# A change to a kernel

A Trainium2 kernel in raw Bass. Each change is traced through the code before it is run; then its result is given, and at the end why.

## The inputs

From the reference program:

~~~python
D_MODEL = 1024
BATCH = 1
SEQ = 256
DEPTH = 2
CTX_LEN = 256
GRID_W = 64
N_HEADS = 8
HEAD_DIM = 64
V_DIM = 2 * HEAD_DIM
QK_W = N_HEADS * 2 * HEAD_DIM
ATTN_WIDTH = N_HEADS * V_DIM
N_FGROUPS = 4
FGROUP_DIM = 128
FOURIER_WIDTH = N_FGROUPS * FGROUP_DIM
F_OFF = 2 * QK_W + ATTN_WIDTH
G_OFF = F_OFF + FOURIER_WIDTH
IN_WIDTH = G_OFF + 2 * D_MODEL
D_FF = 2816
AXIS_DIM = HEAD_DIM // 2
ROPE_BASE = 10000.0
Q_BLOCK = 128
N_MOD = 9
EPS = 1e-6
DEPTH_2 = 1
HEAD_DIM_A = 64
WIDTH_A = D_MODEL // 2
N_HEADS_A = WIDTH_A // HEAD_DIM_A
HEAD_DIM_B = 64
WIDTH_B = D_MODEL // 2
N_HEADS_B = WIDTH_B // HEAD_DIM_B
CONV_K = 5
CHUNK = 64
N_DIR = 2
N_GROUPS = 4
EXPERTS_PER_GROUP = 8
N_EXPERTS = N_GROUPS * EXPERTS_PER_GROUP
TOP_K = 2
D_EXPERT = D_MODEL // 4
N_MOD_2 = 6
NEG_INF = -1e30
SPLIT_WIDTHS = (3 * WIDTH_A, WIDTH_A, 2 * N_DIR * N_HEADS_A,
                2 * WIDTH_B, WIDTH_B, WIDTH_B, 2 * N_DIR * N_HEADS_B, 2 * D_MODEL)
D_IN = sum(SPLIT_WIDTHS)
def setup_inputs(seed=0):
    out = dict(first_inputs(seed))
    for name, value in second_inputs(seed + 1).items():
        if name != "x":
            out[name + "_2"] = value
    return out
def setup_inputs(seed=0):
    import zlib
    import numpy as np
    out = dict(_drawn_inputs(seed))
    spreads = {}
    factors = {'b_mod': 3.855,
     'b_gate': 8.0,
     'lam_params': 3.078,
     'subln_g': 2.938,
     'ada_b_2': 4.746,
     'norm_mix_g_2': 8.0,
     'norm_ffn_g_2': 8.0,
     'gdn_norm_g_2': 8.0,
     'mlstm_i_bias_2': 64.0,
     'mlstm_f_bias_2': 3.054,
     'mlstm_norm_g_2': 64.0,
     'final_norm_g_2': 8.107}
    for name, (base, spread) in spreads.items():
        noise = np.random.default_rng([zlib.crc32(name.encode()), seed]).standard_normal(out[name].shape)
        drawn = base * np.exp(spread * noise) if base else spread * noise
        out[name] = __import__('jax').numpy.asarray(drawn.astype(out[name].dtype))
    for name, factor in factors.items():
        out[name] = (out[name] * factor).astype(out[name].dtype)
    return out
~~~

## The kernel

This version passes the check below. Parts that the changes do not touch are left out, as marked.

~~~python
import itertools
import math
from contextlib import ExitStack
import numpy as np
import concourse.bass as bass
from concourse import mybir
ALU = mybir.AluOpType
ACT = mybir.ActivationFunctionType
AX = mybir.AxisListType
F32 = mybir.dt.float32
F32R = mybir.dt.float32r
D = 1024
# ... lines 13 to 30 left out
C3 = {"tri": (0, 128), "iota": (128, 512), "pick": (640, 256), "g8": (896, 8), "g4": (904, 4), "jcol": (908, 4),
      "jrow": (912, 16), "erow": (928, 32), "pcol": (960, 1), "crow": (961, 7)}
# ... lines 33 to 106 left out
    def inc(self, *event, by=1):
        self.n += by
        if event:
            self.mark(*event)
        return self.sem, by
# ... lines 112 to 131 left out
def ffn_units(l, f):
    out = []
    for half in range(2):
        c = 0
        for m in (1, 1, 2, 2, 2, 2, 1) if (l, f, half) == (0, 0, 0) else (2, 2, 2, 2, 2, 1):
            load = ("fin", l, f, half * 11 + c, m)
            for q in range(m):
                for x in range(2):
                    out.append((("in", l, f, half, c + q, x), load, (q, x), (q, x) == (0, 0), (q, x) == (m - 1, 1)))
            c += m
        for j2 in range(4):
            load = ("fout", l, f, half, j2)
            for q in range(2):
                for part in range(2):
                    out.append((("out", l, f, half, 2 * j2 + q, part), load, (q, part), (q, part) == (0, 0),
                                (q, part) == (1, 1)))
    return out
def mix_units(l, kind):
    out = []
    if kind == "in":
        loads = [("win", l, c * 512, 512) for c in (2, 3, 0, 1)] + [("winv", l, 2048 + c * 512, 512) for c in range(2)] \
            + [("win", l, 3072, 512)]
        for load in loads:
            for q in range(4):
                out.append(((kind, l, len(out)), load, q, q == 0, q == 3))
        return out
    def unit(load, q, n):
        out.append(((kind, l, len(out)), load, q, q == 0, q == n - 1))
    for j in range(8):
        unit(("wgate", l, 1, j // 4), j % 4, 4)
        unit(("wfour", l), j, 8)
    for j in range(8):
        unit(("wgate", l, 0, j // 4), j % 4, 4)
        unit(("wattn", l, j // 4), j % 4, 4)
    for j in range(8):
        unit(("wo", l, j // 4), j % 4, 4)
    return out
GATE_F, FOUR, GATE_L, ATTN, LAST = [lambda j, o=o, d=d: o + d * j for o, d in ((0, 2), (1, 2), (16, 2), (17, 2), (32, 1))]
GATE_A, GATE_B = 4160, 5184
# ... lines 171 to 177 stand in the diff
def slots_of(p):
    kind, n = QUADS[p]
    return range(4 * n, 4 * n + 4) if kind == "first" else range(MAIN + 4 * n, MAIN + 4 * n + 4)
def expert_loads():
    out = []
    for g in range(FOURS // 2):
        quads = (2 * g, 2 * g + 1)
        out += [("eup", n, h) for h in range(2) for p in quads for n in slots_of(p)]
        out += [("edn", n, 0) for p in quads for n in slots_of(p)]
    return out
WIDTH = {"wmodk": 4096, "wmod": 4096, "ada": 4096, "fout": 2816, "win": 4096, "winv": 4096, "wgate": 4096, "wo": 4096, "wfour": 4096, "wattn": 4096,
         "win2": 4096, "gates2": 2048, "br2": 4096, "wout2": 4096, "router": 288}
def width(load):
    return 2048 * load[4] if load[0] == "fin" else WIDTH[load[0]]
def load_order():
    out = [("wmodk", ch) for ch in FIRST_CHUNKS[0:2]]
    def feeder(units, ahead):
        units = list(units)
        def get():
            while units and get.n < get.i + ahead + 1:
                u = units.pop(0)
                get.n += 1
                if u[3]:
                    out.append(u[1])
            get.i += 1
        get.i = get.n = 0
        return get
    def ffn(l, f):
        get = feeder(ffn_units(l, f), AHEAD["ffn"])
        mods = ModSteps(MODS[l, f])
        def fill(n):
            out.extend(load for load, c, q, first, last in mods.take(n) if first)
        for half in range(2):
            for p in range(11):
                get()
                if (l, f, half, p) == (0, 0, 0, 0):
                    out.insert(len(out) - 1, ("wmodk", FIRST_CHUNKS[2]))
                    out.append(("wmodk", FIRST_CHUNKS[3]))
# ... lines 216 to 240 left out
    out.append(("gates2",))
    out.extend(("win2", o, 512) for o in (512, 0, 1024, 1536, 2080, 2592, 3104, 3616, GATE_B, GATE_B + 512, GATE_A))
    out.extend([("br2", 0), ("win2", GATE_A + 512, 512), ("br2", 1), ("wout2", 0), ("wout2", 1)])
    out.append(("router",))
    return out
def interleave(gens, window, apart=0):
    gens, live, turns = iter(gens), [], apart
    while True:
        turns += 1
        while len(live) < window and (turns > apart or not live):
# ... lines 251 to 254 left out
            live.append(g)
# ... lines 256 to 264 left out
def program(nc, ws, cols_d, c0_d, c1_d, c2_d, c3_d, eup_d, edn_d, out_d, known):
    with ExitStack() as ctx:
# ... lines 267 to 286 left out
        unit_full = [tally(f"unit{i}_full") for i in range(UNITS)]
# ... lines 288 to 294 left out
        extra_full = [tally(f"extra{i}_full") for i in range(UNITS)]
        masks = tally("pool_masks")
        mirrored = tally("pool_mirrored")
        X = sb("X", [128, 8, 512])
# ... lines 299 to 301 left out
        BIG = sb("BIG", [128, 24576])
        CA = sb("CA", [128, 2048])
# ... lines 304 to 312 left out
        RS = sb("RS", [128, 512])
# ... lines 314 to 328 left out
        def big(n, *shape):
            a = BIG[:, off[0]:off[0] + n]
# ... lines 331 to 342 left out
        def over(name, word, shape):
            return nc.alloc_sbuf_tensor_at(name, shape, F32R, offset=arena + 4 * word)
        UH, UL = over("UH", 4096, [128, 8, 512]), over("UL", 8192, [128, 8, 512])
        HH, HL = over("HH", 12288, [128, 11, 512]), over("HL", 17920, [128, 11, 512])
        FS = [(over(f"fh{i}", o, [128, 1024]), over(f"fl{i}", o + 1024, [128, 1024]))
              for i, o in enumerate((23552, 25600, 0, 2048))]
        MGH, MGLA, MGLB = over("MGH", 16384, [128, 8, 512]), over("MGLA", 20480, [128, 6, 512]), over("MGLB", 27648, [128, 2, 512])
# ... lines 350 to 404 left out
        def low_parts(e, sp, new=None):
            for n in sp.to_make() if new is None else new:
# ... lines 407 to 409 left out
                e.tensor_tensor(lv, raw_tile(sp.units[n]), hv.bitcast(F32), ALU.subtract).then_inc(*low_done.inc("low", event))
# ... lines 411 to 419 left out
        cb_rows = [CA[:, 0:1024], CA[:, 1024:2048], BIG[:, 23552:24576]]
        sel = st[:, 58:60]
        mod_banks = {}
        Z = [BIG[:, 13824 + 512 * i:14336 + 512 * i] for i in range(4)]
        SCP = BIG[:, 10240:10496].rearrange("p (k c) -> p k c", c=32)
        first_squares = [BIG[:, 512 * k:512 * k + 512] for k in range(8)]
# ... lines 426 to 441 left out
        def dve_mods(e, mods, n, l, f):
            for load, c, q, first, last in mods.take(n):
# ... lines 444 to 452 left out
                if last:
# ... lines 454 to 460 left out
                    else:
                        v = M[:, load[1], :, 4 * ch:4 * ch + 4]
                        e.tensor_tensor(v, v, col(f"bmod{load[1]}", 4 * ch, 4).unsqueeze(1).to_broadcast([128, 2, 4]),
# ... lines 464 to 509 left out
        def act_begin(e):
# ... lines 511 to 518 left out
            for k in range(8):
                e.activation(first_squares[k], X[:, k, :], ACT.Square).then_inc(*act.inc("square", "load", k))
# ... lines 521 to 541 left out
        def dve_begin(e):
# ... lines 543 to 545 left out
            e.tensor_reduce(sel, ident.rearrange("p (g c) -> p c g", g=4)[:, 0:2, :], AX.X, ALU.add).then_inc(*dve.inc())
# ... lines 547 to 549 left out
        def dve_first_norm(e, name, segs, gain, scale, sp):
            def scaled(k):
# ... lines 552 to 556 left out
                e.tensor_tensor(u[:, :], X[:, k, :], NB[:, :], ALU.mult).then_inc(*dve.inc("scaled", name, k))
            def low(k):
# ... lines 559 to 571 left out
            for k in range(2):
                low_parts(e, sp, sp.next_one())
                low(k)
            low(2)
            low(3)
# ... lines 577 to 587 left out
            for k in range(4, 8):
                low(k)
        root, rinv = st[:, 48:52], st[:, 52:56]
        u_tiles = Ring([BIG[:, 8192 + 512 * i:8704 + 512 * i] for i in range(4)], book, known, "u tiles")
        def act_square(e, prev, k, T, gain=None, x=None):
            x = X[:, k, :] if x is None else x
            if k == 0:
                q = RS
# ... lines 596 to 607 left out
        def dve_square_sum(e, prev, k, T):
# ... lines 609 to 613 left out
            e.tensor_tensor(RS[:, 0:T], RS[:, 0:T], rot.of("square sum", prev, k)[:, 0:T], ALU.add).then_inc(
                *dve.inc("square sum", prev, k))
        def pe_stats(e, prev, T, nb_free):
# ... lines 617 to 619 left out
            for t in range(T // 128):
                e.matmul(NB[:, t:t + 1], RS[:, t * 128:t * 128 + 128], ones[:, 0:1], start=t == 0, stop=False,
# ... lines 622 to 627 left out
        def pe_means(e, prev, T, nb_free):
            e.wait_ge(*at("scaled", nb_free, 7))
            e.wait_ge(*at("square sum", prev, 6))
            e.matmul(NB[:, 0:T], ones, RS[:, 0:T], start=True, stop=False, skip_group_check=True)
# ... lines 632 to 640 left out
        def dve_gains(e, segs, gain, scale, ks=slice(0, 8)):
            nseg = len(segs)
            e.wait_ge(*dve.now())
            e.scalar_tensor_tensor(out=AB[:, 0:nseg, ks], in0=scale[:, :, ks], scalar=1.0,
                                   in1=gain[:, ks].unsqueeze(1).to_broadcast([128, nseg, ks.stop - ks.start]), op0=ALU.add,
                                   op1=ALU.mult).then_inc(*dve.inc())
        def act_square_half(e, prev, k, c):
# ... lines 648 to 657 left out
            e.activation(q[:, lo:hi], X[:, k, lo:hi], ACT.Square).then_inc(*act.inc("square", prev, k, c))
        def dve_square_sum_half(e, prev, held, k, c):
# ... lines 660 to 662 left out
            e.tensor_tensor(RS[:, lo:hi], RS[:, lo:hi], rot.of("square sum", prev, k)[:, lo:hi], ALU.add).then_inc(
# ... lines 664 to 666 left out
        def pe_means_first(e, prev, nb_free):
            e.wait_ge(*at("scaled", nb_free, 7))
            e.wait_ge(*at("square sum", prev, 6, 0))
            e.matmul(NB[:, 0:256], ones, RS[:, 0:256], start=True, stop=False, skip_group_check=True)
# ... lines 671 to 673 left out
        def pe_means_second(e, prev, held, name):
# ... lines 675 to 678 left out
            e.matmul(b[:, 0:256], ones, RS[:, 256:512], start=True, stop=False, skip_group_check=True)
# ... lines 680 to 694 left out
        def unsplit(k, lo, hi):
            return BIG[:, 4096 + 512 * k + lo:4096 + 512 * k + hi]
# ... lines 697 to 701 left out
        def dve_scaled(e, name, c, k):
# ... lines 703 to 705 left out
            e.scalar_tensor_tensor(out=unsplit(k, lo, hi), in0=X[:, k, lo:hi], scalar=AB[:, c, k:k + 1], in1=norm_bank(name, c),
# ... lines 707 to 802 left out
        def pe_first_halves(e, name, first, means, between):
            def part(g, c, k):
                unit, wh, wl, b, old = first[g]
                lo, hi = BOTH[c]
                if (c, k) == (0, 0):
                    if old:
                        e.wait_ge(*at(*old))
                    e.wait_ge(*at("low", unit))
# ... lines 811 to 831 left out
        def dve_last_norm(e, name, gain):
            e.wait_ge(*at("spread", name))
            for k in range(8):
                i = e.scalar_tensor_tensor(out=XN[:, k, :], in0=XN[:, k, :], scalar=gain[:, k:k + 1], in1=RS[:, 0:256],
# ... lines 836 to 839 left out
        def pe_pair_means(e, name, prev):
# ... lines 841 to 843 left out
            e.matmul(NB[:, 256:512], ones, RS[:, 256:512], start=True, stop=False, skip_group_check=True)
            e.matmul(NB[:, 256:512], small, RS[:, 0:256], start=False, stop=False, skip_group_check=True)
# ... lines 846 to 851 left out
            e.matmul(NB[:, 0:256], ones, RS[:, 0:256], start=True, stop=False, skip_group_check=True)
            e.matmul(NB[:, 0:256], ones, last[:, 0:256], start=False, stop=True, skip_group_check=True).then_inc(
                *sums.inc("stats", prev))
        def act_norm_pair(e, name, prev, shift):
# ... lines 856 to 859 left out
            e.activation(RS[:, 256:512], NB[:, 256:512], ACT.Exp, scale=-0.5).then_inc(*act.inc("spread", name))
# ... lines 861 to 868 left out
        def dve_norm_pair(e, name, first_gain, gain, scale):
# ... lines 870 to 873 left out
            for k in range(8):
                e.tensor_tensor(U[:, k, 0:256], X[:, k, 0:256], RS[:, 256:512], ALU.mult).then_inc(*dve.inc("scaled", name, k))
        def dve_first_block_out(e, first_gain, i):
            if i == 0:
                e.wait_ge(*at("first spread", "nmix"))
            for k in (2 * i, 2 * i + 1):
                e.scalar_tensor_tensor(out=X[:, k, 0:256], in0=X[:, k, 0:256], scalar=first_gain[:, k:k + 1],
# ... lines 881 to 884 left out
        def dve_add_x(e, name, j, b, gate, segs):
            for c, (lo, hi) in enumerate(segs):
                i = e.scalar_tensor_tensor(out=X[:, j, lo:hi], in0=b[:, lo:hi], scalar=gate[:, c, j:j + 1],
                                           in1=X[:, j, lo:hi], op0=ALU.mult, op1=ALU.add)
                i.then_inc(*dve.inc())
            dve.mark("x", name, j)
        def dve_add_half(e, name, j, c, b, gate):
            lo, hi = BOTH[c]
            e.scalar_tensor_tensor(out=X[:, j, lo:hi], in0=b[:, 0:256], scalar=gate[:, c, j:j + 1], in1=X[:, j, lo:hi],
# ... lines 894 to 905 left out
        def pe_ffn(e, l, f, prev, segs, nb_free):
# ... lines 907 to 915 left out
            for p in range(2):
                for x in range(2):
                    first.append(sp.use() + psum.take("gated", name, 0, p, x))
            def first_products(g, k):
                unit, wh, wl, b, old = first[g]
                if k == 0:
                    if old:
                        e.wait_ge(*at(*old))
                    e.wait_ge(*at("low", unit))
# ... lines 925 to 953 left out
            for half in range(2):
                for p in range(0 if half else 2, 11):
                    for x in range(2):
# ... lines 957 to 960 left out
                        e.wait_ge(*at("low", unit))
# ... lines 962 to 966 left out
                for j in range(8 - len(held)):
# ... lines 968 to 970 left out
                    for part, (k0, k1) in enumerate(((0, 8), (8, 11))):
                        unit, wh, wl = sp.use()
                        e.wait_ge(*at("low", unit))
# ... lines 974 to 980 left out
                for c in range(2 if held else 0):
                    lo, hi = BOTH[c]
                    for j, uses in zip(held, parts):
# ... lines 984 to 986 left out
                        for (unit, wh, wl), (k0, k1) in zip(uses, ((0, 8), (8, 11))):
                            if not c:
                                e.wait_ge(*at("low", unit))
# ... lines 990 to 1038 left out
        def dve_ffn(e, l, f, prev, segs, add=None):
# ... lines 1040 to 1055 left out
            def low(half, p):
# ... lines 1057 to 1059 left out
            for half in range(2):
                for p in range(11):
# ... lines 1062 to 1069 left out
                    if p:
                        low(half, p - 1)
                    dve_mods(e, mods, MOD_IN, l, f)
                low(half, 10)
# ... lines 1074 to 1091 left out
        qT = BIG[:, 8192:12288].rearrange("p (h t) -> p h t", t=512)
        kT = BIG[:, 12288:16384].rearrange("p (h t) -> p h t", t=512)
        fT = BIG[:, 16384:18432].rearrange("p (h t) -> p h t", t=512)
        Vt = [U[:, 2 * i:2 * i + 2, :].rearrange("p a b -> p (a b)") for i in (2, 3)] + [BIG[:, 18432:19456], BIG[:, 23552:24576]]
        PA = [BIG[:, 19456 + 512 * i:19968 + 512 * i] for i in range(8)]
        aT = [U[:, 2 * i:2 * i + 2, :].rearrange("p a (b c) -> p (a b) c", c=256) for i in range(2)]
        cos, sin = CA[:, 128:384], CA[:, 384:640]
        frT = [acc[0], acc[1], RS, CA[:, 0:512]]
        FH = over("FH", 20480, [128, 4, 512])
        FL = [nc.alloc_sbuf_tensor_at(f"FL{g}", [128, 512], F32R, offset=o)
              for g, o in enumerate((acc_at, acc_at + 2048, rs_at, arena + 4 * 28672))]
        AL = over("AL", 12288, [128, 8, 512])
        AH_LOW = over("AHL", 2048, [128, 4, 512])
        AH = [AH_LOW[:, k, :] for k in range(4)] + [over(f"AH{k}", 28672 + 512 * (k - 3), [128, 512])[:, :] for k in range(4, 7)] \
            + [FL[0][:, :]]
        SIDE = BIG[:, 12288:16384].rearrange("p (j t) -> p j t", t=512)
        G0, F0 = 16384, 18432
        GATE_LEAD = [(over("gh", G0, [128, 1024]), over("gl", G0 + 1024, [128, 1024])),
                     (over("f0h", F0, [128, 512]), over("f0l", F0 + 512, [128, 512]))]
# ... lines 1111 to 1130 left out
        def pe_mixer(e, l, prev, nb_free):
# ... lines 1132 to 1135 left out
            def tiles(out, n, xh, xl):
                unit, wh, wl = sp.use()
                e.wait_ge(*at("low", unit))
# ... lines 1139 to 1157 left out
            for c in range(2):
                bs = [psum.take("v", l, c, tt) for tt in range(4)]
                for q in range(4):
                    unit, wh, wl = sp.use()
                    e.wait_ge(*at("low", unit))
# ... lines 1163 to 1251 left out
            def branch(b, xh, xl, done):
                unit, wh, wl = sp.use()
                e.wait_ge(*at("low", unit))
# ... lines 1255 to 1260 left out
            for j in range(8):
# ... lines 1262 to 1272 left out
                branch(b, [FH[:, k, :] for k in range(4)], FL, None if j else "fr low")
# ... lines 1274 to 1289 left out
            for j in range(8 - len(held)):
# ... lines 1291 to 1294 left out
                e.wait_ge(*at("low", uses[0]))
# ... lines 1296 to 1299 left out
            for j, uses in last:
# ... lines 1301 to 1303 left out
                e.wait_ge(*at("low", uses[0]))
# ... lines 1305 to 1459 left out
        def pool_mirror(e, l):
            frT = [acc[0], acc[1], RS, CA[:, 0:512]]
# ... lines 1462 to 1469 left out
        def dve_mixer(e, l, prev, add):
# ... lines 1471 to 1510 left out
            for n, (h, s) in enumerate(jobs):
# ... lines 1512 to 1515 left out
                for qb in range(2):
                    z = 16 + (n % 2) * 16 + qb * 8
                    for c in range(2):
                        e.wait_ge(*at("score", l, n, qb, c))
                        e.tensor_reduce(st[:, z + c:z + c + 1], psum.of("p", l, n, qb, c)[:, 0:nk], AX.X, ALU.min).then_inc(
# ... lines 1521 to 1531 left out
            for g in range(4):
                e.wait_ge(*at("fr high", l, g))
                e.tensor_tensor(FL[g][:, 0:T], frT[g][:, 0:T], FH[:, g, 0:T].bitcast(F32), ALU.subtract).then_inc(
                    *dve.inc("fr low", l, g))
# ... lines 1536 to 1605 left out
        wT = X[:, :, 256:512]
        z_raw = X[:, 0:4, 256:512]
        qg = U[:, :, 256:512]
        blocks = BIG[:, uv_at:uv_at + 1024]
        system = BIG[:, uv_at + 1024:uv_at + 2048]
        terms = [BIG[:, uv_at + 2048 + 256 * i:uv_at + 2304 + 256 * i] for i in range(2)]
        expo_tiles = [BIG[:, uv_at + 2560 + 512 * i:uv_at + 3072 + 512 * i] for i in range(3)]
# ... lines 1613 to 1616 left out
        NEGR, CROSSR = over("NEGR", 28672 + 648, [128, 256]), over("CROSSR", 28672 + 904, [128, 256])
        IDR, ROWR = over("IDR", 28672 + 1160, [128, 128]), over("ROWR", 28672 + 1288, [128, 64])
# ... lines 1619 to 1622 left out
        def row_tile(i):
            return BIG[:, inv_at + 256 * i:inv_at + 256 * i + 256]
        XR, NX, SF, G, GC, BC, LK, LNK, LNQ, CR, AR, EA = [row_tile(i) for i in range(12)]
        vtok_at = 3072
        RHB, RHC, RHA, RHE = [over(n, 4096 + vtok_at + o, [128, 256])
                              for n, o in (("RHB", 512), ("RHC", 768), ("RHA", 1536), ("RHE", 1792))]
        RB = [BIG[0:64, inv_at + 256 * i:inv_at + 256 * i + 256] for i in range(9)] + [RS[0:64, 0:256], RS[0:64, 256:512]]
        MP = RB[10]
        RH4, RH5, RH7 = [over(f"RH{i}", 4096 + inv_at + o, [128, 256]) for i, o in ((4, 3328), (5, 3584), (7, 3840))]
        PICKA, PICKB = over("PICKA", 4096 + inv_at, [128, 1024]), over("PICKB", 4096 + uv_at, [128, 1024])
        SB = BIG[:, cross_at:cross_at + 4096].rearrange("p (s x) -> p s x", s=4)
        hbT = BIG[:, inv_at + 2304:inv_at + 3328].rearrange("p (f t) -> p f t", t=256)
        qb, kb, zs = zf, kf, qf
        og = BIG[:, 23552:24576].rearrange("p (f t) -> p f t", t=256)
        ym = BIG[:, uv_at + 2048:uv_at + 4096].rearrange("p (k t) -> p k t", t=256)
        gb = X[:, :, 256:512]
# ... lines 1639 to 1696 left out
        def dve_conv(e, tag, n):
# ... lines 1698 to 1702 left out
            for i in range(1, 5):
                before = dve.now()
                yield
                e.wait_ge(*before)
# ... lines 1707 to 1770 left out
        def mask_all(e, out, mask, dirs):
            m = mask[:, 0:256].rearrange("p (d i) -> p d i", d=2)
            if dirs is None:
                m = m[:, 0:1, :].unsqueeze(1).to_broadcast([128, 2, 2, 128])
            else:
                m = m.unsqueeze(2).to_broadcast([128, 2, 2, 128])
# ... lines 1777 to 1788 left out
        def act_pick(e, tag, pick):
            for dr in range(2):
                e.copy(pick[:, 512 * dr:512 * dr + 512].rearrange("p (h x) -> p h x", x=64),
                       CA[:, 512 + 32 * dr:520 + 32 * dr].unsqueeze(2).to_broadcast([128, 8, 64])).then_inc(*act.inc("pick", tag, dr))
# ... lines 1793 to 1945 left out
        def dve_blocks(e, h):
# ... lines 1947 to 1950 left out
            for g in range(4):
                p = slice(32 * g, 32 * g + 32)
                e.tensor_tensor(to[p], b[p, 0:256].rearrange("p (t i) -> p t i", t=2)[:, :, p].unsqueeze(1).to_broadcast([32, 2, 2, 32]),
# ... lines 1954 to 1956 left out
        def dve_invert(e):
# ... lines 1958 to 1961 left out
            for m in range(31):
                n = 31 - m
                t = terms[m % 2][:, 0:n * (m + 1)].rearrange("p (y x) -> p y x", x=m + 1)
                before = dve.now()
                yield
                e.wait_ge(*before)
                e.tensor_tensor(t, s[:, m + 1:32, m:m + 1].to_broadcast([128, n, m + 1]),
                                v[:, m:m + 1, 0:m + 1].to_broadcast([128, n, m + 1]), ALU.mult).then_inc(*dve.inc())
                before = dve.now()
                yield
                e.wait_ge(*before)
# ... lines 1973 to 2020 left out
        def dve_chunks(e, h):
            b = psum.of("products", h)
            e.wait_ge(*at("products sum", h))
            for x, (tag, to) in enumerate((("cross", CROSS), ("intra", intra))):
                e.wait_ge(*at(tag + " decay", h))
                e.tensor_tensor(to[:, h, :].rearrange("p (d i) -> p d i", d=2),
                                b[:, 256 * x:256 * x + 256].unsqueeze(1).to_broadcast([128, 2, 256]),
# ... lines 2028 to 2032 left out
        def dve_rhs(e, h):
# ... lines 2034 to 2036 left out
            for x, (src, o) in enumerate(((vtok, 64), (ktok, 0))):
                to = halves_of(r)[:, :, x, :].rearrange("p (d t) e -> p d t e", d=2)
                by = CTE[:, :, o + h:o + h + 33:32].rearrange("p t d -> p d t").unsqueeze(3).to_broadcast([128, 2, 2, 64])
                e.tensor_tensor(to, src[:, :, h * 64:h * 64 + 64].unsqueeze(1).to_broadcast([128, 2, 2, 64]), by, ALU.mult).then_inc(
# ... lines 2041 to 2141 left out
        def dve_kend(e, tag, s, by):
# ... lines 2143 to 2145 left out
            for dr in range(2):
                n, tt, pb = chunk_of(s, dr)
                e.tensor_tensor(kd[pb, :].rearrange("p (h e) -> p h e", e=64), ktok[pb, tt, :].rearrange("p (h e) -> p h e", e=64),
                                by[pb, tt, 32 * dr:32 * dr + 8].unsqueeze(2).to_broadcast([64, 8, 64]), ALU.mult).then_inc(
# ... lines 2150 to 2278 left out
        def act_gate_a(e, j):
            e.wait_ge(*at("gate a proj", j))
            e.activation(ym[:, j, :], psum.of("gate a", j)[:, 0:256], ACT.Sigmoid).then_inc(*act.inc("gate a", j))
        def dve_gate_a(e, j):
            e.wait_ge(*at("gate a", j))
            e.wait_ge(*at("branch proj", 0, j))
            e.tensor_tensor(ym[:, j, :], psum.of("branch", 0, j)[:, 0:256], ym[:, j, :], ALU.mult).then_inc(*dve.inc("branch", 0, j))
# ... lines 2286 to 2289 left out
        def dve_gates_b(e):
# ... lines 2291 to 2317 left out
            def mb(o, p=slice(0, 64)):
                return MP[p, o:o + 4].unsqueeze(2).to_broadcast([p.stop - p.start, 4, 64])
# ... lines 2320 to 2718 left out
        def dve_mlstm(e):
# ... lines 2720 to 2725 left out
            for h in range(8):
# ... lines 2727 to 2729 left out
                e.tensor_tensor(intra[:, h, :].rearrange("p (d i) -> p d i", d=2),
                                psum.of("intra b", h)[:, 0:256].unsqueeze(1).to_broadcast([128, 2, 256]),
# ... lines 2732 to 2787 left out
        row_logits = RS[0:36, 256:512]
        token_root = st[:, 60:62]
        ffn_shift = m2[:, 3]
        YH, YL = over("YH", 4096 + 12288, [128, 8, 256]), over("YL", 4096 + 14336, [128, 8, 256])
        out_sets = [tuple(over(f"{name}{i}", 4096 + o + 1024 * x, [128, 8, 128]) for x, name in enumerate(("oh", "ol")))
# ... lines 2793 to 2801 left out
        def dve_out_low(e, j):
            h, l = out_sets[j % 2]
            e.wait_ge(*at("high", ("out 2", j)))
            e.tensor_tensor(l[:, :, :], out_weights(j), h[:, :, :].bitcast(F32), ALU.subtract).then_inc(
                *low_done.inc("low", ("out 2", j)))
            if j % 4 == 3:
                low_done.mark("slot free", ("wout2", j // 4))
        def pe_merge(e):
# ... lines 2810 to 2812 left out
            def out(j, ks):
                h, l = out_sets[j % 2]
                if ks[0] == 0:
# ... lines 2816 to 2818 left out
                    e.wait_ge(*at("low", ("out 2", j)))
                    out.bank = b
                for k in ks:
                    if j == 0:
                        e.wait_ge(*at("ym low", k))
# ... lines 2824 to 2875 left out
            token_sums(RS, ss, True)
# ... lines 2877 to 2884 left out
        def act_merge(e):
            act_log_exp(e)
            for j in range(8):
                e.wait_ge(*at("merged 2", j))
                e.copy(YH[:, j, :], ym[:, j, :]).then_inc(*hi_done.inc("ym high", j))
# ... lines 2890 to 2898 left out
        def dve_merge(e):
            dve_gains(e, LAT, col("nffn"), m2[:, 4])
            def low(k):
                e.wait_ge(*at("ym high", k))
                e.tensor_tensor(YL[:, k, :], ym[:, k, :], YH[:, k, :].bitcast(F32), ALU.subtract).then_inc(*low_done.inc("ym low", k))
            for j in range(8):
                e.wait_ge(*at("branch proj", 1, j))
                e.tensor_tensor(gb[:, j, :], psum.of("branch", 1, j)[:, 0:256], gb[:, j, :], ALU.mult).then_inc(
                    *dve.inc("branch", 1, j))
                e.wait_ge(*dve.now())
                e.tensor_tensor(ym[:, j, :], ym[:, j, :], gb[:, j, :], ALU.add).then_inc(*dve.inc("merged 2", j))
                if j:
                    low(j - 1)
                if j in (5, 7):
                    dve_out_low(e, j // 6)
            low(7)
            e.wait_ge(*at("loaded", ("router",)))
            e.tensor_tensor(router_terms, router_w, ffn_shift[:, 0, :].unsqueeze(2).to_broadcast([128, 8, 36]), ALU.mult).then_inc(
                *dve.inc())
            e.wait_ge(*dve.now())
            e.tensor_reduce(router_sum.unsqueeze(2), router_terms.rearrange("p k n -> p n k"), AX.X, ALU.add).then_inc(
                *dve.inc("router terms"))
            e.tensor_tensor(router_w, router_w, AB[:, 0, :].unsqueeze(2).to_broadcast([128, 8, 36]), ALU.mult).then_inc(
                *dve.inc("router gains"))
            for j in range(8):
                if j > 1:
                    dve_square_sum(e, "mix2", j - 1, 256)
                if j == 3:
                    e.wait_ge(*at("router shift sums"))
                    e.tensor_copy(router_shift, tail_psum.of("router shift")[:, 0:36]).then_inc(*dve.inc("router shift"))
                if j == 7:
                    e.wait_ge(*at("router rows"))
                    e.tensor_copy(row_logits, NB[0:36, 0:256]).then_inc(*dve.inc("logit rows"))
                e.wait_ge(*at("out 2", j))
                dve_new_x(e, "mix2", j, tail_psum.of("x", "mix2", j)[:, 0:256], m2[:, 2], X[:, j, 0:256])
                if j < 6:
# ... lines 2935 to 2941 stand in the diff
        tri, iota = CA[:, 0:128], CA[:, 128:640]
        own = CA[:, 640:896].rearrange("p (a e) -> p a e", e=32)
        g8, g4, jcol, jrow = CA[:, 896:904], CA[:, 904:908], CA[:, 908:912], CA[:, 912:928]
        erow, pcol, crow = CA[:, 928:960], CA[:, 960:961], CA[:, 961:968]
        off[0] = 0
        def small(*shape):
            n = math.prod(shape)
            a = ACC[:, off[0]:off[0] + n]
            off[0] += n
            if len(shape) == 2:
                a = a.rearrange("p (a b) -> p a b", b=shape[1])
            elif len(shape) == 3:
                a = a.rearrange("p (a b c) -> p a b c", b=shape[1], c=shape[2])
            return a
        logit = small(2, 36)
        t4, gs, ex4 = small(2, 4), small(2, 4), small(2, 4)
        t32 = small(2, 4, 8)
        ing, t8, o1, o2, rest, wsum = (small(2, 8) for _ in range(6))
        m1, m2_, v1, v2, pg, ex, w1, w2 = (small(2, 1) for _ in range(8))
        picks, cmb, posn, pm, beyond, place = (small(2, 32) for _ in range(6))
        count, extra, upto, before = (small(32) for _ in range(4))
        ca, cb = small(2, 1), small(2, 1)
        theirs = small(4, 32)
# ... lines 2965 to 2972 stand in the diff
        up_psum = Ring([ps_tiles[4], ps_tiles[5]], book, known, "up psum")
        work_psum = Ring([ps_tiles[6], NB], book, known, "work psum")
        act_rot = Ring(rot_tiles, book, known, "act rot")
        eloads = expert_loads()
        last = [(len(loads) + i) % SLOTS for i in range(SLOTS)]
        wr_half = [(wr[last[i]][:, UNIT * h:UNIT * h + UNIT], ("slot free", loads[i - 4])) for i in range(4) for h in range(2)]
        wr_half[2], wr_half[4] = [(wr_half[2 * c + 2][0], ("low", ("out 2", 4 * c + 1))) for c in range(2)]
        places = [(wr[last[3]][:, UNIT:2 * UNIT], ("slot free", loads[-5]))]
        places += [(BIG[:, o:o + UNIT], ("mlstm out", 3)) for o in (0, 2048, 4096, 6144, 10240)]
        places.append((U[:, 4:8, :].rearrange("p a b -> p (a b)"), ("mlstm out", 3)))
        places += wr_half[0:2]
# ... lines 2984 to 2997 stand in the diff
            place_of[load], free_with[load] = free.pop(0)
            if place_of[load] not in once:
                free.append((place_of[load], ("slot free", load)))
        issue_order = sorted(range(len(eloads)), key=lambda i: (late.get(i, i), i in late))
        def up_weights(n, h, k):
            t = places[place_of["eup", n, h]][0]
            return t.rearrange("p (k f) -> p k f", k=4)[:, k, :]
        def down_weights(n, q, h):
            t = places[place_of["edn", n, 0]][0]
            return t.rearrange("p (h q d) -> p h q d", h=2, q=2)[:, h, q, :]
        def sp_expert_loads(e):
            for i in issue_order:
                load = eloads[i]
                kind, n, h = load
                if n >= MAIN:
                    continue
                e.wait_ge(*at(*free_with[load]))
                m = place_of[load]
                src = eup_d[128 * n:128 * n + 128, UNIT * h:UNIT * h + UNIT] if kind == "eup" else edn_d[128 * n:128 * n + 128, :]
                to = places[m][0]
                if kind == "edn" and n in slots_of(FOURS - 1):
                    to, src = (to[:, 0:4, :], src[:, 0:4, :]) if len(to.shape) == 3 else (to[:, 0:1024], src[:, 0:1024])
                e.dma_start(to, src).then_inc(*unit_full[m].inc("loaded", load, by=16))
            for n in slots_of(FOURS - 1):
                m = place_of["edn", n, 0]
                to, src = places[m][0], edn_d[128 * n:128 * n + 128, 1024:2048]
                if len(to.shape) == 3:
                    to, src = to[:, 4:8, :], src.rearrange("p (a b) -> p a b", b=256)
                else:
                    to = to[:, 1024:2048]
                e.dma_start(to, src).then_inc(*half_full[n % 4].inc("loaded", ("edn", n, 1), by=16))
        def pool_expert_loads(e):
            e.wait_ge(*at("extra experts"))
            for load in eloads:
                kind, n, h = load
                if n < MAIN:
                    continue
# ... lines 3035 to 3037 left out
                e.indirect_dma_start(places[place_of[load]][0], None, src,
# ... lines 3039 to 3041 left out
        def step(e, i):
            i.then_inc(*dve.inc())
            e.wait_ge(*dve.now())
        def over_t(x, n):
            return x.unsqueeze(1).to_broadcast([128, 2, n])
        def dve_first_max(e, dst, src, m, names, n, tmp, tm):
            step(e, e.tensor_reduce(m, src, AX.X, ALU.max))
            step(e, e.tensor_tensor(tmp, src, m.to_broadcast([128, 2, n]), ALU.is_equal))
            step(e, e.tensor_tensor(tmp, tmp, over_t(names, n), ALU.mult))
            step(e, e.tensor_reduce(tm, tmp, AX.X, ALU.max))
            step(e, e.tensor_tensor(dst, over_t(names, n), tm.to_broadcast([128, 2, n]), ALU.is_equal))
        def by_group(x):
            return x.unsqueeze(2).to_broadcast([128, 2, 4, 8])
        def of_group(x):
            return x.unsqueeze(3).to_broadcast([128, 2, 4, 8])
        def groups(x):
            return x.rearrange("p t (g i) -> p t g i", g=4)
        def row_place(p, tt):
            return PM[:, p // 2 % 2, tt, 128 * (p % 2):128 * (p % 2) + 128]
# ... lines 3061 to 3067 left out
        def dve_beyond_rows(e, n):
            p = QUADS.index(("beyond", n))
            for tt in range(2):
                mask = RS[:, 256 + 128 * tt:384 + 128 * tt]
                step(e, e.tensor_scalar(mask, iota[:, 128 * n:128 * n + 128], ca[:, tt, :], None, ALU.is_equal))
# ... lines 3073 to 3075 left out
        def dve_slot_rows(e, n):
            p = QUADS.index(("first", n))
            for tt in range(2):
                e.tensor_tensor(row_place(p, tt).rearrange("p (a i) -> p a i", i=32),
                                iota[:, 0:32].unsqueeze(1).to_broadcast([128, 4, 32]),
                                pm[:, tt, 4 * n:4 * n + 4].unsqueeze(2).to_broadcast([128, 4, 32]), ALU.is_equal).then_inc(*dve.inc())
        def dve_pick_weights(e):
            e.wait_ge(*at("runner up exp"))
            step(e, e.tensor_reduce(pg, ex4, AX.X, ALU.add))
            step(e, e.reciprocal(pg, pg))
            step(e, e.tensor_scalar(w1, ex, 1.0, None, ALU.add))
            step(e, e.reciprocal(w1, w1))
            step(e, e.tensor_tensor(w1, w1, pg, ALU.mult))
            step(e, e.tensor_tensor(w2, w1, ex, ALU.mult))
            e.tensor_tensor(wsum, o1, w1.to_broadcast([128, 2, 8]), ALU.mult).then_inc(*dve.inc())
            step(e, e.tensor_tensor(t8, o2, w2.to_broadcast([128, 2, 8]), ALU.mult))
            step(e, e.tensor_tensor(wsum, wsum, t8, ALU.add))
            e.tensor_tensor(groups(cmb), by_group(wsum), of_group(gs), ALU.mult).then_inc(*dve.inc("combine"))
        def dve_router(e):
# ... lines 3095 to 3098 left out
            for tt in range(2):
                e.scalar_tensor_tensor(out=logit[:, tt, :], in0=b[:, 64 * tt:64 * tt + 36], scalar=token_root[:, tt:tt + 1],
                                       in1=router_shift, op0=ALU.mult, op1=ALU.add).then_inc(*dve.inc())
            dve.mark("router")
            e.wait_ge(*dve.now())
            g = logit[:, :, 0:4]
            dve_first_max(e, gs, g, m1, g4, 4, t4, m2_)
            e.tensor_tensor(t4, g, m1.to_broadcast([128, 2, 4]), ALU.subtract).then_inc(*dve.inc("group exponents"))
            step(e, e.tensor_tensor(t32, groups(logit[:, :, 4:36]), of_group(gs), ALU.mult))
            step(e, e.tensor_reduce(ing, t32.rearrange("p t g i -> p t i g"), AX.X, ALU.add))
            dve_first_max(e, o1, ing, v1, g8, 8, t8, m2_)
            step(e, e.scalar_tensor_tensor(out=rest, in0=o1, scalar=-3.0e38, in1=ing, op0=ALU.mult, op1=ALU.add))
            dve_first_max(e, o2, rest, v2, g8, 8, t8, m2_)
            e.tensor_tensor(ex, v2, v1, ALU.subtract).then_inc(*dve.inc("runner up"))
            step(e, e.tensor_tensor(t8, o1, o2, ALU.add))
            e.tensor_tensor(groups(picks), by_group(t8), of_group(gs), ALU.mult).then_inc(*dve.inc("picks"))
            e.wait_ge(*dve.now())
            def token_lows(xs):
                for x in xs:
                    e.wait_ge(*at("by token", x))
                    e.scalar_tensor_tensor(out=UTL[:, x, :], in0=xt_bank[x][:, :], scalar=token_root[:, x // 2:x // 2 + 1],
                                           in1=UTH[:, x, :].bitcast(F32), op0=ALU.mult, op1=ALU.subtract).then_inc(
                                               *dve.inc("by token low", x))
            token_lows((0, 2))
            e.wait_ge(*at("place sums"))
            step(e, e.scalar_tensor_tensor(out=pm, in0=ps_tiles[5][:, 0:64].rearrange("p (t n) -> p t n", t=2), scalar=1.0, in1=picks,
                                           op0=ALU.add, op1=ALU.mult))
            dve_group_rows(e, 0)
            token_lows((1, 3))
            e.tensor_copy(posn, ps_tiles[5][:, 0:64].rearrange("p (t n) -> p t n", t=2)).then_inc(*dve.inc("positions"))
            e.wait_ge(*at("count sums"))
            step(e, e.tensor_copy(count, ps_tiles[5][:, 0:32]))
            dve.mark("places")
            dve_pick_weights(e)
            dve_slot_weights(e, 0)
            step(e, e.tensor_tensor(more, count.unsqueeze(2).to_broadcast([128, 32, 7]), crow.unsqueeze(1).to_broadcast([128, 32, 7]),
                                    ALU.is_gt))
# ... lines 3136 to 3148 stand in the diff
            e.tensor_copy(extra_ids[:, 32:48], ids).then_inc(*dve.inc("extra experts"))
            e.tensor_tensor(theirs, before.unsqueeze(1).to_broadcast([128, 4, 32]), jcol.unsqueeze(2).to_broadcast([128, 4, 32]),
                            ALU.is_le).then_inc(*dve.inc())
            step(e, e.tensor_tensor(t128, upto.unsqueeze(1).to_broadcast([128, 4, 32]),
                                    jcol.unsqueeze(2).to_broadcast([128, 4, 32]), ALU.is_gt))
            e.tensor_tensor(theirs, theirs, t128, ALU.mult).then_inc(*dve.inc())
            step(e, e.scalar_tensor_tensor(out=beyond, in0=posn, scalar=32.0, in1=picks, op0=ALU.is_ge, op1=ALU.mult))
            step(e, e.scalar_tensor_tensor(out=place, in0=over_t(before, 32), scalar=32.0, in1=posn, op0=ALU.mult, op1=ALU.add))
            step(e, e.scalar_tensor_tensor(out=place, in0=place, scalar=-31.0, in1=beyond, op0=ALU.add, op1=ALU.mult))
            e.tensor_reduce(ca, place, AX.X, ALU.max).then_inc(*dve.inc())
            step(e, e.tensor_reduce(cb, place, AX.X, ALU.add))
            step(e, e.tensor_tensor(cb, cb, ca, ALU.subtract))
            dve_group_rows(e, 1)
        def act_router(e):
            e.wait_ge(*at("stats", "mix2"))
            e.activation(st[:, 58:60], tail_psum.of("token sums")[:, 0:2], ACT.Ln, scale=1.0 / D, bias=eps[:, :]).then_inc(*act.inc())
            e.wait_ge(*act.now())
            e.activation(token_root, st[:, 58:60], ACT.Exp, scale=-0.5).then_inc(*act.inc("token roots"))
            e.wait_ge(*act.now())
            for x in (0, 2, 1, 3):
                e.wait_ge(*at("x turned", x))
                e.activation(UTH[:, x, :], xt_bank[x][:, :], ACT.Identity, scale=token_root[:, x // 2:x // 2 + 1]).then_inc(
                    *act.inc("by token", x))
            e.wait_ge(*at("group exponents"))
            e.activation(ex4, t4, ACT.Exp).then_inc(*act.inc())
            e.wait_ge(*at("runner up"))
            e.activation(ex, ex, ACT.Exp).then_inc(*act.inc("runner up exp"))
        def pe_router(e):
            b = ps_tiles[5]
            e.wait_ge(*at("picks"))
            e.matmul(b[:, 0:64], tri, picks.rearrange("p t n -> p (t n)"), start=True, stop=False, skip_group_check=True)
            e.matmul(b[:, 32:64], ones, picks[:, 0, :], start=False, stop=True, skip_group_check=True).then_inc(
                *sums.inc("place sums"))
        def pe_counts(e):
            c = ps_tiles[5]
            e.wait_ge(*at("positions"))
            e.matmul(c[:, 0:32], ones, picks[:, 0, :], start=True, stop=False, skip_group_check=True)
# ... lines 3186 to 3189 left out
        def pe_collect(e, g, n):
# ... lines 3191 to 3195 left out
            if g == 0 and n % 2 == 0:
                e.wait_ge(*at("by token low", 2 + n // 2))
            for k in (2 * n, 2 * n + 1):
                o = 256 * (k % 2)
                for tt in range(2):
                    for part in (UTL, UTH):
                        i = e.matmul(b[:, o:o + 256], part[:, 2 * tt + k // 4, (k % 4) * 128:(k % 4) * 128 + 128],
                                     PM[:, g % 2, tt, :], start=tt == 0 and part is UTL, stop=tt == 1 and part is UTH,
# ... lines 3204 to 3229 left out
        def dve_slot_weights(e, g):
# ... lines 3231 to 3238 left out
            step(e, e.tensor_reduce(cw[:, 2 * g:2 * g + 2].unsqueeze(2), t64, AX.X, ALU.add))
# ... lines 3240 to 3265 left out
        def pe_down(e, p, hs=(0, 1)):
# ... lines 3267 to 3269 left out
            for h in hs:
                b, old = work_psum.take("out low", p, h)
# ... lines 3272 to 3282 left out
        def pe_return(e, p, js=range(8)):
            e.wait_ge(*at("turned out", p))
            for j in js:
                if j % 4 == 0:
                    e.wait_ge(*at("out low", p, j // 4))
# ... lines 3288 to 3296 left out
        def pe_experts(e):
# ... lines 3298 to 3300 left out
            for g in range(FOURS // 2):
                a, b = 2 * g, 2 * g + 1
                pe_up(e, a, 0)
                if g == 0:
                    e.wait_ge(*at("places"))
# ... lines 3306 to 3347 left out
        def act_out(e, n, hs=range(2)):
            for h in hs:
# ... lines 3350 to 3352 left out
                e.copy(OH[:, 512 * h:512 * h + 512], work_psum.of("out low", n, h)[:, :]).then_inc(*act.inc("out high", n, h))
# ... lines 3354 to 3374 left out
        squares = [(BIG[:, 8192 + 256 * j:8448 + 256 * j]) for j in range(8)]
# ... lines 3376 to 3384 left out
        def act_last_root(e):
# ... lines 3386 to 3388 left out
            e.activation(RS[:, 0:256], root_bank[:, 0:256], ACT.Exp, scale=-0.5).then_inc(*act.inc("spread", "fin2"))
# ... lines 3390 to 3394 left out
        def dve_out(e, n, hs=range(2)):
            for h in hs:
                b = work_psum.of("out low", n, h)
                e.wait_ge(*at("out high", n, h))
                e.tensor_tensor(OL[:, 512 * h:512 * h + 512], b[:, :], OH[:, 512 * h:512 * h + 512].bitcast(F32),
                                ALU.subtract).then_inc(*dve.inc("out low", n, h))
# ... lines 3401 to 3422 left out
        def _(e):
# ... lines 3424 to 3426 left out
            for n, load in enumerate(loads):
                if n == 0:
                    e.dma_start(X[:, :, :].rearrange("p a b -> p (a b)"), ws[0:128 * 4096].rearrange("(p w) -> p w", p=128)).then_inc(
# ... lines 3430 to 3548 left out
def columns(I):
# ... lines 3550 to 3577 left out
    low = [zero, zero, rows(I["mlstm_f_bias_2"][0]), -one]
    put("rows", np.concatenate([np.concatenate(top, axis=1), np.concatenate(low, axis=1)], axis=0))
    return o
WORDS = 110923776 - 32 * 128 * 6144
def kernel(**inputs):
    import concourse.bacc as _bacc
    from concourse.bass_utils import run_bass_kernel_spmd as _run
    I = {k: np.asarray(v) for k, v in inputs.items()}
# ... lines 3586 to 3608 left out
~~~

## The check

Each version is built for the chip and then run in the instruction-level simulator with its race detector on. The run must end, and the outputs must be finite and agree with the reference within bounds. A version can fail by a data race, a semaphore race, a deadlock, NaN or inf, wrong values, a read of memory that it has not written, or a refusal by the build. The simulator fills memory that was never written with NaN and refuses most reads of bytes that still belong to an earlier tile. The race detector takes semaphore waits and drains, with what follows from them, as order. Queue order serves between TensorE's matmuls and transposes, except in the row-tile case below; on another engine it does not order a compute instruction's write after an earlier compute instruction's read, whatever the distance. It also counts as data races, when nothing orders them, two engines on one PSUM bank and 32-partition quadrant, reads included; two matmuls from different row tiles of one tiling mode into one bank and quadrant; and two Pool instructions in which different Q7 cores both read or both write the same 16 partitions, the cores being counted from each operand's start partition. A wait on an engine's compute instruction covers its earlier compute instructions. Most reads of SBUF or PSUM bytes last written under another tensor's name are refused, padding included.

## Change 1, to the kernel above

~~~diff
--- before.py
+++ after.py
@@ -171,7 +171,7 @@
 BLOCK = 32
 MAIN = 32
 UNIT = 2048
-UNITS = 20
+UNITS = 21
 QUADS = [("first", 0), ("first", 1), ("first", 2), ("beyond", 0), ("first", 3), ("beyond", 1), ("first", 4), ("beyond", 2),
          ("first", 5), ("beyond", 3), ("first", 6), ("first", 7)]
 FOURS = len(QUADS)
@@ -2935,7 +2935,7 @@
                     dve_out_low(e, j + 2)
         XG = [BIG[:, 8192 + 2048 * i:10240 + 2048 * i].rearrange("p (k n) -> p k n", k=8) for i in range(2)]
         UTH, UTL = over("UTH", 4096 + 12288, [128, 4, 512]), over("UTL", 4096 + 14336, [128, 4, 512])
-        PM = over("PM", 4096 + 20480, [128, 2, 2, 256])
+        PM = over("PM", 28672 + 976, [128, 2, 2, 256])
         actT = [BIG[:, 21504 + 256 * i:21760 + 256 * i].rearrange("p (k n) -> p k n", k=2) for i in range(2)]
         PT = [over(f"PT{i}", 4096 + 22016 + 256 * i, [128, 256]) for i in range(2)]
         OH, OL = over("OH", 4096 + 22528, [128, 1024]), over("OL", 4096 + 23552, [128, 1024])
@@ -2965,8 +2965,8 @@
         cw = small(FOURS)
         ids = small(16)
         assert off[0] <= 960, off[0]
-        t512, u512 = [BIG[:, o:o + 512].rearrange("p (j e) -> p j e", e=32) for o in (23552, 24064)]
-        more = BIG[:, 23552:23776].rearrange("p (e j) -> p e j", j=7)
+        t256, u256 = [RS[:, o:o + 256].rearrange("p (j e) -> p j e", e=32) for o in (0, 256)]
+        more = RS[:, 0:224].rearrange("p (e j) -> p e j", j=7)
         t128 = RS[:, 0:128].rearrange("p (a e) -> p a e", e=32)
         t64 = RS[:, 128:192].rearrange("p (a e) -> p a e", e=32)
         acc_bank = [ps_tiles[i] for i in range(4)]
@@ -2984,14 +2984,15 @@
         places.append((BIG[:, 16384:16384 + UNIT], ("branch proj", 1, 7)))
         places.append((X[:, 0:4, :].rearrange("p a b -> p (a b)"), ("x", "mix2", 3)))
         places.append((ROT[:, :], ("stats", "mix2")))
-        places += wr_half[2:5]
-        places.append((BIG[:, 21504:21504 + UNIT], ("ym low", 7)))
+        places += wr_half[2:4]
+        places += [(BIG[:, o:o + UNIT], ("ym low", 7)) for o in (20480, 22528)]
         places += wr_half[5:7]
+        places.append(wr_half[4])
         places.append((X[:, 4:8, :].rearrange("p a b -> p (a b)"), ("x", "mix2", 7)))
         places.append((BIG[:, 18432:18432 + UNIT], ("out 2", 7)))
         assert len(places) == UNITS
-        once = (5, 11, 15)
-        late = {15: 12, 10: 13, 19: 16, 11: 18, 17: 18.5}
+        once = (5, 11, 14, 15)
+        late = {14: 12, 15: 12, 10: 13, 18: 14, 20: 16, 19: 17.5, 11: 18, 17: 18.5}
         place_of, free_with = {}, {}
         free = [(m, place[1]) for m, place in enumerate(places)]
         for load in eloads:
@@ -3136,13 +3137,15 @@
             step(e, e.tensor_reduce(extra.unsqueeze(2), more, AX.X, ALU.add))
             step(e, e.tensor_tensor_scan(upto, extra, extra, 0.0, ALU.add, ALU.bypass))
             step(e, e.tensor_tensor(before, upto, extra, ALU.subtract))
-            e.tensor_tensor(t512, before.unsqueeze(1).to_broadcast([128, 16, 32]), jrow.unsqueeze(2).to_broadcast([128, 16, 32]),
-                            ALU.is_le).then_inc(*dve.inc())
-            step(e, e.tensor_tensor(u512, upto.unsqueeze(1).to_broadcast([128, 16, 32]),
-                                    jrow.unsqueeze(2).to_broadcast([128, 16, 32]), ALU.is_gt))
-            step(e, e.tensor_tensor(t512, t512, u512, ALU.mult))
-            step(e, e.tensor_tensor(t512, t512, erow.unsqueeze(1).to_broadcast([128, 16, 32]), ALU.mult))
-            step(e, e.tensor_reduce(ids.unsqueeze(2), t512, AX.X, ALU.add))
+            for i in range(2):
+                j = slice(8 * i, 8 * i + 8)
+                e.tensor_tensor(t256, before.unsqueeze(1).to_broadcast([128, 8, 32]), jrow[:, j].unsqueeze(2).to_broadcast([128, 8, 32]),
+                                ALU.is_le).then_inc(*dve.inc())
+                step(e, e.tensor_tensor(u256, upto.unsqueeze(1).to_broadcast([128, 8, 32]),
+                                        jrow[:, j].unsqueeze(2).to_broadcast([128, 8, 32]), ALU.is_gt))
+                step(e, e.tensor_tensor(t256, t256, u256, ALU.mult))
+                step(e, e.tensor_tensor(t256, t256, erow.unsqueeze(1).to_broadcast([128, 8, 32]), ALU.mult))
+                step(e, e.tensor_reduce(ids[:, j].unsqueeze(2), t256, AX.X, ALU.add))
             step(e, e.tensor_scalar(ids, ids, pcol, None, ALU.add))
             e.tensor_scalar(extra_ids[:, 0:16], ids, 2.0, None, ALU.mult).then_inc(*dve.inc())
             e.tensor_scalar(extra_ids[:, 16:32], ids, 2.0, 1.0, ALU.mult, ALU.add).then_inc(*dve.inc())
~~~

### Trace

1. The hunks, in order.
   - `UNITS` goes 20 → 21, giving one more `unit_full` and one more `extra_full` semaphore.
   - `PM` moves from arena word 24576 to word 29648.
   - `t512, u512` (BIG 23552 and 24064) become `t256, u256` in RS 0:256 and 256:512. `more` moves from BIG 23552 to RS 0:224.
   - `places`: `wr_half[4]` moves later, and BIG 21504 is replaced by BIG 20480 and BIG 22528. `once` and `late` are renumbered.
   - The expert-id computation runs as two passes of 8 rows each.

2. Count of `places`: 1 + 5 + 1 + 2 + 1 + 1 + 1 = 12 up to ROT. Then `wr_half[2:4]` gives 14, two BIG units 16, `wr_half[5:7]` 18, `wr_half[4]` 19, X 20, BIG 18432 21. The assert holds.
   Indices: 10 is X low, 11 ROT, 12 and 13 are wr halves 2 and 3, 14 is BIG 20480:22528, 15 is BIG 22528:24576, 16 and 17 are wr halves 5 and 6, 18 is wr half 4, 19 is X high, 20 is BIG 18432:20480. Two more semaphores are needed. The Trainium skill's overview gives 256 per core, and the total here cannot be formed from the printed lines.

3. Where is PM now? `BIG` starts at arena word 4096, since `PM` was written `4096 + 20480` among the BIG overlays, and it has 24576 words. So CA spans words 28672 to 30720. PM has 2·2·256 = 1024 words per partition and occupies CA columns 976 to 2000.
   The C3 table ends at `"crow": (961, 7)`, column 968. Every later view (`tri`, `iota`, `own`, `g8` … `crow`) stays below 968, so no printed table is overwritten, and 48 words remain above.

4. Earlier users of CA 976:2000: `CROSSR` (904:1160), `IDR` (1160:1288) and `ROWR` (1288:1352), whose placement beside the `XR`, `NX` and `CROSS` definitions puts them in the second block's mixers. `cb_rows` is from the start. Could one of their reads be unfinished when DVE first writes PM in `dve_group_rows(e, 0)`?
   That write follows waits on `"place sums"` (PE) and `"by token"` (ACT), both much later on those queues than the mixers, and a wait covers an engine's earlier compute instructions. The C3 load itself precedes, because the rows are compared against `iota`. Closed for all printed users.

5. Are PM bytes written under PM's own name before they are read? `row_place(p, tt)` is `PM[:, p // 2 % 2, tt, 128 * (p % 2):…+128]`. Quads 0 and 1 fill index 0 and quads 2 and 3 fill index 1, each with both `tt`. `pe_collect(g)` reads `PM[:, g % 2, tt, :]`, a whole pair. The dtype stays F32R through `over`. Only the address differs.

6. RS scratch. Before `more`, RS 128:192 is `t64` in `dve_slot_weights(e, 0)`, whose reduce into `cw` is a `step`, so it is waited for. The `more` write is a step and the reduce to `extra` is a step. Only then does pass i = 0 write `t256`.
   RS 256:512 earlier held `row_logits`, read by PE to make the tokens' logits. DVE consumed that result before `"router"`. The square sums in RS were read by the matmuls ending in `"stats", "mix2"`; ACT waits for that before it makes the token roots, and DVE's `by token` waits follow it. No outside reader remains.

7. The loop by hand. Pass 0: j = 0:8. `t256` is written without a wait. `u256` is written at other bytes, and its step waits for both. Then multiply, multiply by `erow`, and reduce to `ids[:, 0:8]`, each waited for. Pass 1: j = 8:16; its `t256` write follows the finished reduce.
   Shapes: `[128, 8, 32]` from `before` and from `jrow[:, 8:16]`; the reduce output is `[128, 8, 1]`. All 16 ids are written before `pcol` is added, and their values equal those of the single pass. `t128` and the beyond masks (RS 256:512) come later, after steps. Closed.

8. Places 14 and 15 are filled after `("ym low", 7)`. Does anything still use BIG 20480:24576?
   `low(7)` is on DVE after branch proj 1,7 and after `ym high` 7. So every earlier DVE access, PE up to the branches and ACT up to that copy are covered, `og` at 23552 included. Old PM and old `t512`/`more` were the printed later users of 20480:21504 and 23552:24576, and both have left. The definitions of `router_terms` and of the `out_sets` offsets are not printed; a tile there would matter, but no printed line puts one there.

9. Later tenants of those bytes: `actT` 21504:22016, `PT` 22016:22528, `OH` 22528:23552, `OL` 23552:24576. Load i takes place i for i < 21, so place 14 holds `("eup", 6, 1)` and place 15 `("eup", 7, 1)`.
   Both are consumed in quad 1's second up half. The old place 15 overlapped `actT` while holding expert 7 of that same half, so the order that protected it also covers expert 6, an earlier load in the same group. `OH` and `OL` are written only after down products. Both places are in `once`, so nothing is reloaded over them. The exact actT wait is in left-out lines.

10. SP order by key: 0–9, 12, 14, 15, 13, 10, 18, 16, 20, 19, 11, 17, 21, …. Can a wait block an earlier need?
    The releases run: low of out 1, ym low 7, slot free of wout2 0 (out low 3), x 3, low of out 5, slot free of wout2 1 (out low 7), out 2 of 7, x 7, stats, router slot. That matches the sequence of `dve_merge`: `wr_half[4]` becomes free at j = 3, after x 3. No inversion is found.

11. Reuse. Loads 21–37 take places 0–4, 6–10, 12, 13, 16–20; afterwards load i follows load i − 17. Old loads 20–36 took 0–4, 6–10, 12–14, 16–19. Comparing predecessors: load 31 waited for 13 and now waits for 12; 34 waits for 17 in both; 36 for 19 in both; 37 for 20 in both. None waits for a later load, so no new slot cycle appears.

12. Weighing. The riskiest new access is the early DMA into BIG 20480:24576. `("ym low", 7)` closes it against the printed past users, and the moves of PM, `more` and the id scratch close it against the printed later users. What remains is an unprinted tile in those ranges or in CA 976:2000. The forecast is that the version passes.

Verdict before the run: it passes the check (chance of passing: 82 in 100).

### Result

The version passed the check. It also gave the right result on a Trainium2 chip.

## Why change 1 passed

A near version failed with a data race:

~~~text
RaceCondition: Single-core race (core 0)
WRITE(OL_103) without proper synchronization with prior op READ(BIG) which is PE instruction #12200, but this WRITE is only synchronized with PE instructions through #12197.
Prior Instruction I-14678 :  PE Matmult out=[dt.float32@ps6_set+32768:[[512, 32], [1, 512]]] in=[dt.float32@BIG_set+23552:[[24576, 128], [1, 512]], dt.float32@BIG_set+21568:[[24576, 128], [1, 32]]] start_tensor_calc=True stop_tensor_calc=False tile_size=(128, 32) tile_position=(0, 64) 
[cut]
~~~

From that version to this one:

~~~diff
--- before.py
+++ after.py
@@ -2985,13 +2985,13 @@
         places.append((X[:, 0:4, :].rearrange("p a b -> p (a b)"), ("x", "mix2", 3)))
         places.append((ROT[:, :], ("stats", "mix2")))
-        places += wr_half[2:5]
-        places.append((BIG[:, 20480:20480 + UNIT], ("ym low", 7)))
+        places += wr_half[2:4]
+        places += [(BIG[:, o:o + UNIT], ("ym low", 7)) for o in (20480, 22528)]
         places += wr_half[5:7]
+        places.append(wr_half[4])
         places.append((X[:, 4:8, :].rearrange("p a b -> p (a b)"), ("x", "mix2", 7)))
         places.append((BIG[:, 18432:18432 + UNIT], ("out 2", 7)))
-        places.insert(18, (BIG[:, 22528:22528 + UNIT], ("ym low", 7)))
         assert len(places) == UNITS
-        once = (5, 11, 15, 18)
-        late = {15: 12, 18: 12.5, 10: 13, 20: 16, 19: 17.5, 11: 18, 17: 18.5}
+        once = (5, 11, 14, 15)
+        late = {14: 12, 15: 12, 10: 13, 18: 14, 20: 16, 19: 17.5, 11: 18, 17: 18.5}
         place_of, free_with = {}, {}
         free = [(m, place[1]) for m, place in enumerate(places)]
~~~

The riskiest spot is BIG 22528:24576, a weight place whose words `OH` (22528:23552) and `OL` (23552:24576) later overwrite.

Here it is place 15. Load 15 is `("eup", 7, 1)`, an up weight, and `once` contains 15, so nothing reloads it. The kernel before the change already kept this load at BIG 21504:23552, under `actT`, `PT` and the whole of `OH`. It passed, so `OH` is written after those weights are read. The write of `OL` waits in turn on `at("out high", n, h)`.

In the near version `places.insert(18, …)` gave the same words to load 18, `("edn", 2, 0)`: down weights of quad 0. The message agrees: tile position (0, 64), activations at 21568 = 21504 + 64 (expert 2's columns), weights at 23552 = 22528 + 1024, which `down_weights` makes h = 1, q = 0. `dve_out` waits per half, so `OL` for h = 0 is likely what was written while h = 1 still had to be read. PE was synchronized through #12197; the read was #12200.

The deciding rule comes from the message: a write needs a wait that covers another engine's earlier read of the same bytes. Listing the BIG units as places 14 and 15 keeps down weights out of these words.

The trace in hindsight. Step 9 decided it: it named the loads in places 14 and 15 and used the old place 15. Its "written only after down products" is too loose, since `dve_out` waits for one half; it rested on left-out lines for the order of reads and writes.

Step 8 is false in calling old PM and old `t512`/`more` "the printed later users of 20480:21504 and 23552:24576": `OL` is a later user of 23552:24576 too, as step 9 lists. Step 12 repeats the error: the moves of PM, `more` and the id scratch do not close BIG 20480:24576 against `actT`, `PT`, `OH` and `OL`, which are printed later users as well.

Step 4's list is incomplete: `AH4` to `AH6` also lay in CA 512:2048.

The recounts of 21 places, the issue order and loads 21 to 37 agree. The result settles, for this run, the doubts about unprinted tiles, the semaphore total and RS reuse.

To carry over. When weight buffers are renumbered over memory that a later stage overwrites, work out which load each index receives and check that the later write's wait covers that load's last read, half by half.
